# mLSTM cell phase: reorder state update and carried-state products on the tensor and vector engines, and move the head normalisation of early chunks to the scalar engine

A Trainium2 kernel in raw Bass, reviewed for correctness before it was run.

## The reference

~~~python
import math
import jax, jax.numpy as jnp
from jax import lax
import numpy as np
D_MODEL = 1024
BATCH = 1
SEQ = 512
DEPTH = 2
MIX_W = 768
XATT_HEADS = 4
XATT_DH = 64
XATT_W = XATT_HEADS * XATT_DH
MEM_LEN = 256
CONV_K = 3
ML_HEADS = 6
ML_DH = MIX_W // ML_HEADS
CHUNK = 128
D_IN_CONV = 3 * MIX_W + XATT_W
D_IN_MLSTM = 4 * MIX_W + 2 * ML_HEADS + XATT_W
N_CONV = (DEPTH + 1) // 2
N_MLSTM = DEPTH // 2
N_EXPERTS = 32
N_GROUPS = 8
EXPERTS_PER_GROUP = N_EXPERTS // N_GROUPS
TOP_K = 2
D_FF = 512
MOE_BLOCK = 128
ALPHA = (2.0 * DEPTH) ** 0.25
BETA = (8.0 * DEPTH) ** -0.25
LN_EPS = 1e-5
kernel_name = "hybrid_conv_mlstm_xattn_moe_deepnorm"
def layer_norm(x, g, b):
    xf = x.astype(jnp.float32)
    mu = jnp.mean(xf, axis=-1, keepdims=True)
    var = jnp.mean(jnp.square(xf - mu), axis=-1, keepdims=True)
    return ((xf - mu) * lax.rsqrt(var + LN_EPS) * g + b).astype(x.dtype)
def conv_mixer(x, w_in, conv_w):
    proj = x @ w_in
    bg = proj[..., :MIX_W]
    cg = proj[..., MIX_W:2 * MIX_W]
    xin = proj[..., 2 * MIX_W:3 * MIX_W]
    q_mem = proj[..., 3 * MIX_W:]
    u = cg * xin
    seq = u.shape[1]
    up = jnp.pad(u, ((0, 0), (CONV_K - 1, 0), (0, 0)))
    c = (conv_w[0] * up[:, 0:seq] + conv_w[1] * up[:, 1:seq + 1] + conv_w[2] * up[:, 2:seq + 2])
    return bg * c, q_mem
def mlstm_cell(q, k, v, log_i, log_f):
    nb, nh, seq, dh = q.shape
    nc = seq // CHUNK
    q = q.reshape(nb, nh, nc, CHUNK, dh)
    k = k.reshape(nb, nh, nc, CHUNK, dh)
    v = v.reshape(nb, nh, nc, CHUNK, dh)
    log_i = log_i.reshape(nb, nh, nc, CHUNK)
    log_f = log_f.reshape(nb, nh, nc, CHUNK)
    b = jnp.cumsum(log_f, axis=-1)
    g = b[..., -1]
    a = g[..., None] - b + log_i
    def step(carry, inp):
        c_st, n_st, m_st = carry
        kc, vc, ac, gc = inp
        m_new = jnp.maximum(gc + m_st, ac.max(-1))
        decay = jnp.exp(gc + m_st - m_new)
        w = jnp.exp(ac - m_new[..., None])
        c_new = decay[..., None, None] * c_st + jnp.einsum('bhl,bhld,bhle->bhde', w, kc, vc)
        n_new = decay[..., None] * n_st + jnp.einsum('bhl,bhld->bhd', w, kc)
        return (c_new, n_new, m_new), (c_st, n_st, m_st)
    init = (jnp.zeros((nb, nh, dh, dh), jnp.float32),
            jnp.zeros((nb, nh, dh), jnp.float32),
            jnp.zeros((nb, nh), jnp.float32))
    xs = (jnp.moveaxis(k, 2, 0), jnp.moveaxis(v, 2, 0), jnp.moveaxis(a, 2, 0), jnp.moveaxis(g, 2, 0))
    _, (c_prev, n_prev, m_prev) = lax.scan(step, init, xs)
    c_prev = jnp.moveaxis(c_prev, 0, 2)
    n_prev = jnp.moveaxis(n_prev, 0, 2)
    m_prev = jnp.moveaxis(m_prev, 0, 2)
    causal = jnp.tril(jnp.ones((CHUNK, CHUNK), dtype=bool))
    d = jnp.where(causal, b[..., :, None] - b[..., None, :] + log_i[..., None, :], -jnp.inf)
    inter = b + m_prev[..., None]
    m_t = jnp.maximum(d.max(-1), inter)
    s = jnp.einsum('bhcld,bhcsd->bhcls', q, k) * jnp.exp(d - m_t[..., None])
    w_inter = jnp.exp(inter - m_t)
    num = (jnp.einsum('bhcls,bhcsd->bhcld', s, v)
           + w_inter[..., None] * jnp.einsum('bhcld,bhcde->bhcle', q, c_prev))
    den = s.sum(-1) + w_inter * jnp.einsum('bhcld,bhcd->bhcl', q, n_prev)
    h = num / jnp.maximum(jnp.abs(den), jnp.exp(-m_t))[..., None]
    return h.reshape(nb, nh, seq, dh)
def mlstm_mixer(x, w_in, gate_b, norm_g):
    nb, seq, _ = x.shape
    proj = x @ w_in
    o0 = 4 * MIX_W
    def heads(t):
        return t.reshape(nb, seq, ML_HEADS, ML_DH).transpose(0, 2, 1, 3).astype(jnp.float32)
    q = heads(proj[..., 0:MIX_W])
    k = heads(proj[..., MIX_W:2 * MIX_W]) * (ML_DH ** -0.5)
    v = heads(proj[..., 2 * MIX_W:3 * MIX_W])
    o_gate = proj[..., 3 * MIX_W:4 * MIX_W]
    log_i = (proj[..., o0:o0 + ML_HEADS] + gate_b[:ML_HEADS]).astype(jnp.float32).transpose(0, 2, 1)
    log_f = jax.nn.log_sigmoid((proj[..., o0 + ML_HEADS:o0 + 2 * ML_HEADS]
                                + gate_b[ML_HEADS:]).astype(jnp.float32)).transpose(0, 2, 1)
    q_mem = proj[..., o0 + 2 * ML_HEADS:]
    h = mlstm_cell(q, k, v, log_i, log_f)
    mu = jnp.mean(h, axis=-1, keepdims=True)
    var = jnp.mean(jnp.square(h - mu), axis=-1, keepdims=True)
    h = ((h - mu) * lax.rsqrt(var + LN_EPS)).transpose(0, 2, 1, 3).reshape(nb, seq, MIX_W)
    h = (h * norm_g).astype(x.dtype)
    return jax.nn.sigmoid(o_gate) * h, q_mem
def cross_attention(q_mem, mem, w_kv):
    nb, seq, _ = q_mem.shape
    kv = mem @ w_kv
    k = kv[..., :XATT_W].reshape(nb, -1, XATT_HEADS, XATT_DH)
    v = kv[..., XATT_W:].reshape(nb, -1, XATT_HEADS, XATT_DH)
    q = q_mem.reshape(nb, seq, XATT_HEADS, XATT_DH)
    s = jnp.einsum('bshd,bmhd->bhsm', q, k).astype(jnp.float32) * (XATT_DH ** -0.5)
    p = jax.nn.softmax(s, axis=-1).astype(v.dtype)
    return jnp.einsum('bhsm,bmhd->bshd', p, v).reshape(nb, seq, XATT_W)
def grouped_moe(x2, router_w, router_b, w_gate, w_up, w_down):
    n_tok, d = x2.shape
    scores = jax.nn.sigmoid((x2 @ router_w).astype(jnp.float32))
    sel = (scores + router_b).reshape(n_tok, N_GROUPS, EXPERTS_PER_GROUP)
    group_score = lax.top_k(sel, TOP_K)[0].sum(-1)
    _, g_idx = lax.top_k(group_score, 1)
    in_group = jnp.take_along_axis(sel, g_idx[:, :, None], axis=1)[:, 0]
    _, local = lax.top_k(in_group, TOP_K)
    expert = g_idx * EXPERTS_PER_GROUP + local
    gates = jnp.take_along_axis(scores, expert, axis=1)
    gates = gates / gates.sum(-1, keepdims=True)
    n_asg = n_tok * TOP_K
    e_flat = expert.reshape(n_asg)
    tok_flat = jnp.repeat(jnp.arange(n_tok, dtype=jnp.int32), TOP_K)
    g_flat = gates.reshape(n_asg)
    counts = jax.ops.segment_sum(jnp.ones((n_asg,), jnp.int32), e_flat, num_segments=N_EXPERTS)
    padded = (counts + MOE_BLOCK - 1) // MOE_BLOCK * MOE_BLOCK
    pad_end = jnp.cumsum(padded)
    pad_start = pad_end - padded
    start = jnp.cumsum(counts) - counts
    order = jnp.argsort(e_flat)
    e_sorted = e_flat[order]
    dest = pad_start[e_sorted] + (jnp.arange(n_asg, dtype=jnp.int32) - start[e_sorted])
    n_rows = ((n_asg + MOE_BLOCK - 1) // MOE_BLOCK + N_EXPERTS) * MOE_BLOCK
    n_blocks = n_rows // MOE_BLOCK
    tok_buf = jnp.zeros((n_rows,), jnp.int32).at[dest].set(tok_flat[order])
    gate_buf = jnp.zeros((n_rows,), x2.dtype).at[dest].set(g_flat[order].astype(x2.dtype))
    block_start = jnp.arange(n_blocks, dtype=jnp.int32) * MOE_BLOCK
    block_expert = jnp.clip(jnp.searchsorted(pad_end, block_start, side='right'), 0, N_EXPERTS - 1)
    xb = x2[tok_buf].reshape(n_blocks, MOE_BLOCK, d)
    def expert_block(args):
        xblk, e = args
        h = jax.nn.silu(xblk @ w_gate[e]) * (xblk @ w_up[e])
        return h @ w_down[e]
    yb = lax.map(expert_block, (xb, block_expert)).reshape(n_rows, d)
    return jnp.zeros_like(x2).at[tok_buf].add(yb * gate_buf[:, None])
def setup_inputs(seed: int = 0) -> dict:
    key = jax.random.key(seed)
    ks = jax.random.split(key, 20)
    f32 = jnp.float32
    nrm = lambda k, s, sc: jax.random.normal(k, s, f32) * sc
    gate_i = nrm(ks[5], (N_MLSTM, ML_HEADS), 0.1)
    gate_f = jax.random.uniform(ks[6], (N_MLSTM, ML_HEADS), f32, 3.0, 6.0)
    return {
        "x": nrm(ks[0], (BATCH, SEQ, D_MODEL), 1.0),
        "mem": nrm(ks[1], (BATCH, MEM_LEN, D_MODEL), 1.0),
        "conv_w_in": nrm(ks[2], (N_CONV, D_MODEL, D_IN_CONV), D_MODEL ** -0.5),
        "conv_w": nrm(ks[3], (N_CONV, CONV_K, MIX_W), CONV_K ** -0.5),
        "mlstm_w_in": nrm(ks[4], (N_MLSTM, D_MODEL, D_IN_MLSTM), D_MODEL ** -0.5),
        "mlstm_gate_b": jnp.concatenate([gate_i, gate_f], axis=-1),
        "mlstm_norm_g": 1.0 + nrm(ks[7], (N_MLSTM, MIX_W), 0.02),
        "w_kv_mem": nrm(ks[8], (DEPTH, D_MODEL, 2 * XATT_W), D_MODEL ** -0.5),
        "w_out": nrm(ks[9], (DEPTH, MIX_W + XATT_W, D_MODEL), (MIX_W + XATT_W) ** -0.5 * BETA),
        "ln1_g": 1.0 + nrm(ks[10], (DEPTH, D_MODEL), 0.02),
        "ln1_b": nrm(ks[11], (DEPTH, D_MODEL), 0.02),
        "ln2_g": 1.0 + nrm(ks[12], (DEPTH, D_MODEL), 0.02),
        "ln2_b": nrm(ks[13], (DEPTH, D_MODEL), 0.02),
        "router_w": nrm(ks[14], (D_MODEL, N_EXPERTS), D_MODEL ** -0.5),
        "router_b": nrm(ks[15], (N_EXPERTS,), 0.01),
        "w_gate": nrm(ks[16], (DEPTH, N_EXPERTS, D_MODEL, D_FF), D_MODEL ** -0.5),
        "w_up": nrm(ks[17], (DEPTH, N_EXPERTS, D_MODEL, D_FF), D_MODEL ** -0.5),
        "w_down": nrm(ks[18], (DEPTH, N_EXPERTS, D_FF, D_MODEL), D_FF ** -0.5 * BETA),
    }
def reference(x, mem, conv_w_in, conv_w, mlstm_w_in, mlstm_gate_b, mlstm_norm_g, w_kv_mem, w_out,
              ln1_g, ln1_b, ln2_g, ln2_b, router_w, router_b, w_gate, w_up, w_down):
    nb, seq, d = x.shape
    for i in range(DEPTH):
        j = i // 2
        if i % 2 == 0:
            h_loc, q_mem = conv_mixer(x, conv_w_in[j], conv_w[j])
        else:
            h_loc, q_mem = mlstm_mixer(x, mlstm_w_in[j], mlstm_gate_b[j], mlstm_norm_g[j])
        h_mem = cross_attention(q_mem, mem, w_kv_mem[i])
        y = jnp.concatenate([h_loc, h_mem], axis=-1) @ w_out[i]
        x = layer_norm(ALPHA * x + y, ln1_g[i], ln1_b[i])
        m = grouped_moe(x.reshape(nb * seq, d), router_w, router_b,
                        w_gate[i], w_up[i], w_down[i]).reshape(nb, seq, d)
        x = layer_norm(ALPHA * x + m, ln2_g[i], ln2_b[i])
    return x
_drawn_inputs = setup_inputs
def setup_inputs(seed=0):
    import zlib
    import numpy as np
    out = dict(_drawn_inputs(seed))
    spreads = {}
    factors = {'mlstm_norm_g': 3.743}
    for name, (base, spread) in spreads.items():
        noise = np.random.default_rng([zlib.crc32(name.encode()), seed]).standard_normal(out[name].shape)
        drawn = base * np.exp(spread * noise) if base else spread * noise
        out[name] = __import__('jax').numpy.asarray(drawn.astype(out[name].dtype))
    for name, factor in factors.items():
        out[name] = (out[name] * factor).astype(out[name].dtype)
    return out
~~~

## The kernel before

This version passed the check below.

Parts that the change does not touch are left out, as marked.

~~~python
import concourse.bass as bass
from concourse import mybir
from contextlib import ExitStack
F32 = mybir.dt.float32
F32R = mybir.dt.float32r
BF16 = mybir.dt.bfloat16
I32 = mybir.dt.int32
U32 = mybir.dt.uint32
ALU = mybir.AluOpType
ACT = mybir.ActivationFunctionType
AX = mybir.AxisListType
P = 128
D_MODEL = 1024
SEQ = 512
DEPTH = 2
MIX_W = 768
XATT_HEADS = 4
XATT_DH = 64
XATT_W = XATT_HEADS * XATT_DH
MEM_LEN = 256
ML_HEADS = 6
ML_DH = MIX_W // ML_HEADS
CHUNK = 128
N_CHUNKS = SEQ // CHUNK
N_EXPERTS = 32
N_GROUPS = 8
PER_GROUP = N_EXPERTS // N_GROUPS
D_FF = 512
ALPHA = (2.0 * DEPTH) ** 0.25
LN_EPS = 1e-5
TT = SEQ // P
KT = D_MODEL // P
MT = MEM_LEN // P
BLK = 64
RING = 3
W_UNIT = 4096
W_EXP = 3 * W_UNIT
UNITS = 3 * RING + 1
STREAM = [("gu", 0, 0), ("gu", 0, 1)]
# ... lines 40 to 42 left out
SLOTS = 128
BIG = 1e30
SMALLS = 352
GATE_ROWS = 96 + ML_HEADS
PLACE = (0, 1, 2, 5, 4, 6, 8, 7, 3, 9)
EARLY = (0, 0)
HALVED = 2
# ... lines 50 to 58 left out
def build_trunk(nc, x, xT_in, memT_in, conv_slabs, conv_qm, mlstm_w_in, smalls, w_kv_mem, w_out,
                ln1_g, ln1_b, ln2_g, ln2_b, w_pack, out):
    ctx = ExitStack()
    with ctx:
        phase_sems = []
        def sb(name, shape, dt=F32, at=ctx):
            return at.enter_context(nc.sbuf_tensor(name, shape, dt))
        def sem(name, at=ctx):
            if at is ctx:
                return ctx.enter_context(nc.semaphore(name))
            handle = nc.alloc_semaphore(name=name)
# ... lines 70 to 111 left out
        bank = [ctx.enter_context(nc.psum_tensor(f"bank{i}", [P, 512], F32)) for i in range(8)]
# ... lines 113 to 115 left out
        x1_dram = [nc.dram_tensor(f"x1_rows_{l}", [2 * SEQ, D_MODEL // 2], F32, kind="Internal").ap()
                   for l in range(DEPTH)]
        x2_dram = nc.dram_tensor("x2_rows", [SEQ, D_MODEL], F32, kind="Internal").ap()
        top_dram = nc.dram_tensor("top_rows", [N_CHUNKS, ML_HEADS * P], F32, kind="Internal").ap()
# ... lines 120 to 157 left out
        class Attention:
# ... lines 159 to 165 left out
            def scores(self, j, t):
                return self.banks[j][t // 2][:, (t % 2) * 256:(t % 2) * 256 + 256]
            def pe(self, pe, step, p):
                rows = [slice(64 * j, 64 * j + 64) for j in range(2)]
                if step == "S":
                    if p:
                        pe.wait_ge(self.copied, 4 * p)
# ... lines 173 to 176 left out
                    last.then_inc(self.scored, 1)
                elif step == "T":
                    pe.wait_ge(self.normed, 2 * p + 2)
                    for j in range(2):
# ... lines 181 to 185 left out
                else:
# ... lines 187 to 194 left out
                    last.then_inc(self.valued, 1)
            def dve(self, dve, step, p):
                if step == "S":
                    dve.wait_ge(self.scored, p + 1)
                    if p:
# ... lines 200 to 208 left out
                    for j in range(2):
                        dve.wait_ge(self.exped, 2 * p + j + 1)
                        dve_chain.then(nc.vector.reciprocal(self.inv[:, 4 * j:4 * j + 4], self.total[:, 4 * j:4 * j + 4]))
                        nc.vector.tensor_tensor(self.probs[:, 4 * j:4 * j + 4, :], self.probs[:, 4 * j:4 * j + 4, :],
                                                self.inv[:, 4 * j:4 * j + 4].unsqueeze(2).broadcast_to([P, TT, MEM_LEN]),
                                                ALU.mult).then_inc(self.normed, 1)
                elif step == "T":
                    if p:
                        dve.wait_ge(self.valued, p)
# ... lines 218 to 221 left out
                else:
                    dve.wait_ge(self.valued, p + 1)
                    nc.vector.tensor_copy(headsT[:, 6 + p, :], bank[5][:, :]).then_inc(self.out, 1)
            def act(self, act, step, p):
                if step != "S":
                    return
                act.wait_ge(self.maxed, p + 1)
# ... lines 229 to 247 left out
        def conv_blocks(ph, pad, onehot, ln_rows):
# ... lines 249 to 280 left out
            UB = 3
# ... lines 282 to 560 left out
        def out_blocks(l, ph, mem_l, pad, ln_rows, conv, xgT0, ln2_rows, xturned, xcopied, stored, indexed):
# ... lines 562 to 580 left out
            CODE_BANK, FIRST_BANK, T_BANK, GW_BANK = bank[1], bank[2:4], bank[6:8], bank[6]
            CODES, PICKED, POS_AT = 2 + PER_GROUP, N_EXPERTS + N_GROUPS, 256
# ... lines 583 to 809 left out
            def out_dve(dve):
                then = dve_chain.then
                V = nc.vector
# ... lines 813 to 937 left out
        def expert_phase(l, mem_l):
# ... lines 939 to 941 left out
            with ph:
# ... lines 943 to 976 left out
                X_BANK, H_BANK, GU_BANK, Y_BANK, ACC = bank[0], bank[1], bank[2:4], bank[4:6], bank[6:8]
                LN_BANK = (bank[7], bank[5])
# ... lines 979 to 981 left out
                LAST = N_EXPERTS - 1
# ... lines 983 to 991 left out
                with nc.Block() as block:
# ... lines 993 to 1285 left out
                    def _(dve):
                        dve_chain.bind(dve)
                        then = dve_chain.then
                        V = nc.vector
# ... lines 1290 to 1389 left out
        def later_blocks(l, ph, x1_rows, to_rows, ln_g, ln_b, scattered, acc_read):
# ... lines 1391 to 1409 left out
            again, scaled, var_ready, std_ready, normed, put = (
                s(n) for n in ("again", "scaled", "var", "std", "normed", "put"))
            def turns(eng, step, begin=None, before=None, after=None):
                top = eng.value_load(most_rows[0:1, 0:1], min_val=0, max_val=SEQ)
                with eng.If(top > BLK):
                    if before:
                        before()
                    with eng.Fori(0, SEQ // BLK) as b:
                        with eng.If(top > b * BLK):
                            if begin:
                                begin(b)
                            with eng.Fori(0, N_EXPERTS) as e:
                                step(e, b * N_EXPERTS + e, b)
                            eng.nop()
                        with eng.Else():
# ... lines 1425 to 1430 left out
            def later_sp(sp):
                def before():
                    for i in range(3):
                        sp.wait_ge(scattered[i], 16 * len(range(i, N_GROUPS, 3)))
                    for t in range(TT):
                        sp.dma_start(x_sb[:, t, :], x1_rows[t * P:(t + 1) * P, :]).then_inc(again, 16)
                def step(e, n, b):
                    sp.wait_ge(y_done, n + 1)
                    for h, done in ((0, in_gu1), (1, in_gu1), (2, in_dn1)):
                        sp.dma_start(unit(3 + h), w_pack[l, bass.ds(e, 1), h].rearrange("o p x -> p (o x)")).then_inc(done, 16)
                def after():
# ... lines 1442 to 1444 left out
                    sp.wait_ge(put, 16 * TT)
                turns(sp, step, before=before, after=after)
            def later_pool(pool):
                def step(e, n, b):
                    pool.wait_ge(xturned, n + 1)
                    pool.wait_ge(code_read, n + 1)
                    nc.gpsimd.tensor_tensor(rows_idx, idx, no_rows, ALU.add).then_inc(indexed, 1)
                    pool.drain()
                    nc.gpsimd.indirect_dma_start(xg, None, x1_dram[l],
                                                 bass.IndirectOffsetOnAxis(ap=rows_idx, axis=0)).then_inc(gathered, 16)
                turns(pool, step)
            def later_pe(pe):
                def before():
                    pe.wait_ge(acc_read, N_GROUPS)
                    for free in (y_done, xturned, combined):
                        pe.sem_inc(free, 1)
                def step(e, n, b):
                    pe.wait_ge(marked, n + 1)
                    for h in range(2):
# ... lines 1464 to 1502 left out
                    for t in range(TT):
# ... lines 1504 to 1507 left out
                        last.then_inc(combined, 1)
                turns(pe, step, before=before)
            def later_act(act):
                def step(e, n, b):
                    act.wait_ge(gu_done, n + 1)
                    nc.scalar.activation(silu, bank[2][:, 0:256], ACT.Silu).then_inc(activated, 1)
                def after():
                    for t in range(TT):
                        std_of_tile(act, t, var_ready, std_ready)
                turns(act, step, after=after)
            def later_dve(dve):
                V = nc.vector
# ... lines 1520 to 1526 left out
                def begin(b):
                    V.tensor_scalar(later_rows, later_rows, float(BLK), None, ALU.add).then_inc(moved, 1)
                def step(e, n, b):
                    col = lambda a: a[:, :, bass.ds(e, 1)].broadcast_to([P, TT, BLK])
                    dve.wait_ge(moved, b + 1)
                    dve.wait_ge(combined, 4 * n + 1)
                    V.tensor_tensor(mark, col(pos_or_none), later_rows.unsqueeze(1).broadcast_to([P, TT, BLK]),
                                    ALU.is_equal).then_inc(marked, 1)
                    dve.wait_ge(marked, n + 1)
                    V.tensor_tensor(gated, mark, col(gate_of_expert), ALU.mult).then_inc(gated_half, 1)
                    dve.wait_ge(gated_half, n + 1)
                    V.tensor_scalar(gated2[:, :, 0, :], gated, 1.0 / ALPHA, None, ALU.mult)
# ... lines 1539 to 1561 left out
                def after():
                    for t in range(TT):
# ... lines 1564 to 1576 left out
                        V.scalar_tensor_tensor(x, x, m[:, 2:3], ln_b, ALU.mult, ALU.add).then_inc(normed, 1)
                turns(dve, step, begin, before, after)
            return later_sp, later_pool, later_pe, later_act, later_dve
        def mlstm_phase():
            ph = ExitStack()
            ph.callback(end_phase)
            HD = ML_DH + 1
            with ph:
# ... lines 1585 to 1588 left out
                kT = take(3072, 3072).rearrange("p (h s) -> p h s", h=ML_HEADS)
                v_aug = take(6144, TT * ML_HEADS * HD).rearrange("p (t h d) -> p t h d", t=TT, h=ML_HEADS)
                probsT = take(9240, 2048).rearrange("p (m t) -> p m t", m=2 * MT)
                top_row, total_row = R1[0:ML_HEADS, 11288:11800], sb("top_next", [ML_HEADS, 1 + 2 * N_CHUNKS], at=ph)
# ... lines 1593 to 1600 left out
                cell = lambda i, n: R0[:, 4096 + i * 784:4096 + i * 784 + ML_HEADS * n].rearrange("p (h d) -> p h d", h=ML_HEADS)
                S, kw, qC, state = cell(1, P), cell(2, P), cell(3, HD), cell(4, HD)
                ex_late = sb("ex_late", [P, 2, ML_HEADS * P], at=ph)
                ex_rows = [take(9240 + ML_HEADS * P * c, ML_HEADS * P) if c < 2 else ex_late[:, c - 2, :] for c in range(N_CHUNKS)]
# ... lines 1605 to 1616 left out
                shift6 = [sb(f"shift6_{i}", [P, ML_HEADS], at=ph) for i in range(2)]
                decay = pos_or_none[:, :, :].rearrange("p t e -> p (t e)")[:, 0:ML_HEADS * N_CHUNKS].rearrange(
                    "p (h c) -> p h c", h=ML_HEADS)
                consts, cols_read = s("consts"), s("cols_read")
# ... lines 1621 to 1634 left out
                IN_CELL = len(pieces) - 1
# ... lines 1636 to 1683 left out
                with nc.Block() as block:
                    @block.gpsimd
                    def _(pool):
# ... lines 1687 to 1689 left out
                        then(nc.gpsimd.affine_select(out=row_sel[:, :, :], in_=row_sel[:, :, :], compare_op=ALU.not_equal,
                                                     fill=1.0, base=0, pattern=[[-1, ML_HEADS], [0, P]], channel_multiplier=1))
                        then(nc.gpsimd.memset(v_aug[:, :, :, ML_DH:HD], 1.0))
                        nc.gpsimd.memset(decay_out[:, :], 0.0).then_inc(consts, 1)
                    @block.sync
# ... lines 1695 to 1835 left out
                    def _(dve):
                        dve_chain.bind(dve)
                        then = dve_chain.then
                        V = nc.vector
                        m = 0
                        for st in split_script:
# ... lines 1842 to 1856 left out
                            elif kind == "cols":
                                dve.wait_ge(cols_turned, 1)
                                V.tensor_copy(cols[:, :, :].rearrange("p c x -> p (c x)"), bank[7][:, :])
                                V.tensor_copy(decay[:, :, :].rearrange("p h c -> p (h c)"),
                                              bank[5][:, 0:ML_HEADS * N_CHUNKS]).then_inc(cols_read, 1)
                            elif kind == "W":
# ... lines 1863 to 1908 left out
                cell_phase(ph, locals_of=dict(qT=qT, kT=kT, v_aug=v_aug, ogate=ogate, row_sel=row_sel, cols=cols, top_row=top_row,
                                              ex=ex, S=S, kw=kw, qC=qC, state=state, den=den, stat6=stat6, mv6=mv6, std6=std6, shift6=shift6,
                                              att_w=att_w, att_w_raw=att_w_raw, att_hi=att_hi, att_half=att_half, in_att_w=in_att_w,
                                              decay=decay, hh=hh, split_in_cell=(IN_CELL, raw_weights(None, IN_CELL)[0][0])))
        def cell_phase(ph, locals_of):
            d = locals_of
            qT, kT, v_aug, ogate, row_sel, cols, top_row = (d[n] for n in ("qT", "kT", "v_aug", "ogate", "row_sel", "cols", "top_row"))
            ex, S, kw, qC, state, den = (d[n] for n in ("ex", "S", "kw", "qC", "state", "den"))
            stat6, mv6, std6, shift6, decay, hh = (d[n] for n in ("stat6", "mv6", "std6", "shift6", "decay", "hh"))
            att_w, att_w_raw, att_hi, att_half, in_att_w = (d[n] for n in ("att_w", "att_w_raw", "att_hi", "att_half", "in_att_w"))
            HD = ML_DH + 1
# ... lines 1920 to 1924 left out
            weighed = s("weighed")
            k_turned, k_weighed, inter, intra, added = s("k_turned"), s("k_weighed"), s("inter"), s("intra"), s("added")
            updated, state_ready, var6, std_done = s("updated"), s("state_ready"), s("var6"), s("std_done")
            h_ready, h_turned, h_out, inter_read = s("h_ready"), s("h_turned"), s("h_out"), s("inter_read")
            scored, shifted, normed6 = s("scored"), s("shifted"), s("normed6")
            att_w_hi, att_w_lo = s("att_w_hi"), s("att_w_lo")
            turned_into = lambda c: pair(6 if c == N_CHUNKS - 1 else 4, P)
            third = lambda w: bank[6][:, 0:3 * w].rearrange("p (h d) -> p h d", h=3)
            pair = lambda b, w: [bank[b + i][:, 0:3 * w].rearrange("p (h d) -> p h d", h=3) for i in range(2)]
            W_COL, EM_COL, WS_COL = 0, 64, 96
            with nc.Block() as block:
# ... lines 1936 to 1946 left out
                def _(pe):
# ... lines 1948 to 1953 left out
                                pe.wait_ge(o_out, c)
                            if c == 0 and k == 6:
                                pe.wait_ge(w_lo, 1)
                            hi, lo = (by_2(a)[:, k % 2, :] for a in o_half[k // 2])
                            z = slice(c * P, (c + 1) * P)
                            for w, xh in ((hi, x_hi), (hi, x_lo), (lo, x_hi)):
                                last = nc.tensor.matmul(bank[7][:, :], xh[:, k, z], w, start=(k == 0 and w is hi and xh is x_hi),
                                                        stop=(k == KT - 1 and w is lo))
                            if k == KT - 1:
                                last.then_inc(o_done, 1)
                    def front(c, fill):
                        z = slice(c * P, (c + 1) * P)
                        open_gates(fill)
                        if c:
                            pe.wait_ge(state_ready, c)
                        for h in range(ML_HEADS):
                            last = nc.tensor.matmul(pair(2, P)[h // 3][:, h % 3, :], kT[:, h, z], qT[:, h, z], start=True, stop=True)
                        last.then_inc(scored, 1)
                        if c < N_CHUNKS - 1:
                            if c:
                                pe.wait_ge(k_weighed, c)
                            for h in range(ML_HEADS):
                                last = nc.tensor.transpose(pair(0, P)[h // 3][:, h % 3, :], kT[:, h, z], ident[:, :])
                            last.then_inc(k_turned, 1)
                    def turn_out(c):
                        pe.wait_ge(h_ready, c + 1)
                        if c < N_CHUNKS - 1:
                            pe.wait_ge(added, 2 * min(c + 2, N_CHUNKS))
                        for h in range(ML_HEADS):
                            if c == N_CHUNKS - 1 and h == 3:
                                last.then_inc(h_turned, 1)
                                pe.wait_ge(h_ready, c + 2)
                                pe.wait_ge(o_out, N_CHUNKS)
                            last = nc.tensor.transpose(turned_into(c)[h // 3][:, h % 3, :], hh[c % 2][:, h, :], ident[:, :])
                        last.then_inc(h_turned, 1)
                    def attended(j, tiles):
                        for t in tiles:
                            h_hi, h_lo = att_hi[j][:, t * P:(t + 1) * P], att_half[1][:, j, t * P:(t + 1) * P]
                            for i, (a, w) in enumerate(((h_hi, att_w[0]), (h_lo, att_w[0]), (h_hi, att_w[1]))):
                                nc.tensor.matmul(bank[t][:, :], a, w[:, j, :], start=(j == 0 and i == 0), stop=False)
                    def with_state(c, i):
                        pe.wait_ge(state_ready, c)
                        if 2 * c - 2 + i:
                            pe.wait_ge(inter_read, 2 * c - 2 + i)
                        for j in range(3):
                            last = nc.tensor.matmul(third(HD)[:, j, :], qT[:, 3 * i + j, c * P:(c + 1) * P], state[:, 3 * i + j, :],
                                                    start=True, stop=True)
                        last.then_inc(inter, 1)
                    def within(c):
                        pe.wait_ge(weighed, c + 1)
                        if c:
                            pe.wait_ge(added, 2 * c)
                        if c >= 2:
                            pe.wait_ge(h_out, 2 * (c - 1))
                        for h in range(ML_HEADS):
                            last = nc.tensor.matmul(pair(4, HD)[h // 3][:, h % 3, :], S[:, h, :], v_aug[:, c, h, :],
                                                    start=True, stop=True)
                        last.then_inc(intra, 1)
                    def update(c):
                        pe.wait_ge(k_weighed, c + 1)
                        pe.wait_ge(weighed, c + 1)
                        for h in range(ML_HEADS):
                            last = nc.tensor.matmul(pair(2, HD)[h // 3][:, h % 3, :], kw[:, h, :], v_aug[:, c, h, :],
                                                    start=True, stop=True)
                        last.then_inc(updated, 1)
                    front(0, 0)
                    open_gates(6)
                    within(0)
                    update(0)
                    front(1, 0)
                    open_gates(2)
                    for c in range(1, N_CHUNKS - 1):
                        with_state(c, 0)
                        open_gates(2)
                        update(c)
                        within(c)
                        with_state(c, 1)
                        front(c + 1, 2)
                        open_gates(4)
                        turn_out(c - 1)
                    with_state(N_CHUNKS - 1, 0)
                    open_gates(4)
                    within(N_CHUNKS - 1)
                    with_state(N_CHUNKS - 1, 1)
                    open_gates(4)
                    pe.wait_ge(att_w_lo, 1)
                    pe.wait_ge(weighed, N_CHUNKS)
                    pe.wait_ge(k_weighed, N_CHUNKS - 1)
                    attended(0, range(TT))
                    attended(1, range(2))
                    turn_out(N_CHUNKS - 2)
                    pe.wait_ge(inter_read, 2 * N_CHUNKS - 2)
                    turn_out(N_CHUNKS - 1)
                    attended(1, range(2, TT))
                @block.scalar
                def _(act):
                    def write_out(c):
                        act.wait_ge(h_turned, c + 1)
                        for i in range(1 if c == N_CHUNKS - 1 else 2):
                            for j in range(3):
                                h = 3 * i + j
                                last = nc.scalar.mul(headsT[:, h, c * P:(c + 1) * P], turned_into(c)[i][:, j, :], norm_g_sb[:, h:h + 1])
                            last.then_inc(h_out, 1)
                    def normalise(c, step):
                        act.wait_ge(shifted, step)
                        for h in range(3, ML_HEADS):
                            last = nc.scalar.activation(hh[c % 2][:, h, :], hh[c % 2][:, h, :], ACT.Identity,
                                                        bias=shift6[c % 2][:, h:h + 1], scale=std6[c % 2][:, h:h + 1])
                        last.then_inc(normed6, 1)
                    def gate(c):
                        act.wait_ge(o_done, c + 1)
                        nc.scalar.activation(ogate[:, c, 256:768], bank[7][:, :], ACT.Sigmoid).then_inc(o_out, 1)
                    nc.scalar.copy(by_2(o_half[3][0]), last_raw).then_inc(w_hi, 1)
                    act.wait_ge(in_att_w, 16)
                    nc.scalar.copy(att_w[0][:, :, :], att_w_raw).then_inc(att_w_hi, 1)
                    for c in range(N_CHUNKS):
                        if c == N_CHUNKS - 1:
                            normalise(c - 1, 1)
                        gate(c)
                        if 0 < c < N_CHUNKS - 1:
                            write_out(c - 1)
                        act.wait_ge(var6, c + 1)
                        nc.scalar.activation(std6[c % 2][:, :], mv6[c % 2][:, :, 1], ACT.Sqrt, bias=eps_col[:, :]).then_inc(std_done, 1)
                    normalise(N_CHUNKS - 1, 2)
                    write_out(N_CHUNKS - 2)
                    write_out(N_CHUNKS - 1)
                @block.vector
                def _(dve):
                    dve_chain.bind(dve)
                    then = dve_chain.then
                    V = nc.vector
                    three = lambda a, i: a[:, 3 * i:3 * i + 3, :]
                    col = lambda c, kind, i, w: cols[:, c, kind + 3 * i:kind + 3 * i + 3].unsqueeze(2).broadcast_to([P, 3, w])
                    def weigh_keys(c):
                        dve.wait_ge(k_turned, c + 1)
                        if c:
                            dve.wait_ge(updated, c)
                        for i in range(2):
                            last = V.tensor_tensor(three(kw, i), pair(0, P)[i], col(c, WS_COL, i, P), ALU.mult)
                        last.then_inc(k_weighed, 1)
                    def weigh_scores(c):
                        dve.wait_ge(scored, c + 1)
                        if c:
                            dve.wait_ge(intra, c)
                        for i in range(2):
                            last = V.tensor_tensor(three(S, i), pair(2, P)[i], three(ex[c], i), ALU.mult)
                        last.then_inc(weighed, 1)
                    def sums_and_state(c):
                        for i in range(2):
                            if c:
                                dve.wait_ge(inter, 2 * c - 1 + i)
                                V.tensor_tensor(three(qC, i), third(HD), col(c, W_COL, i, HD), ALU.mult).then_inc(inter_read, 1)
                                dve.wait_ge(inter_read, 2 * c - 1 + i)
                            dve.wait_ge(intra, c + 1)
                            if c:
                                last = V.tensor_tensor(three(qC, i), pair(4, HD)[i], three(qC, i), ALU.add)
                            else:
                                last = V.tensor_copy(three(qC, i), pair(4, HD)[i])
                            last.then_inc(added, 1)
                        dve.wait_ge(added, 2 * c + 2)
                        if c < N_CHUNKS - 1:
                            dve.wait_ge(updated, c + 1)
                            for h in range(ML_HEADS):
                                new = pair(2, HD)[h // 3][:, h % 3, :]
                                if c:
                                    last = V.scalar_tensor_tensor(state[:, h, :], state[:, h, :], decay[:, h, c:c + 1], new,
                                                                  ALU.mult, ALU.add)
                                else:
                                    last = V.tensor_copy(state[:, h, :], new)
                            last.then_inc(state_ready, 1)
                    def divide(c):
                        dcol = qC[:, :, ML_DH]
                        then(V.scalar_tensor_tensor(den[:, :], dcol, -1.0, dcol, ALU.mult, ALU.max))
                        then(V.tensor_tensor(den[:, :], den[:, :], cols[:, c, EM_COL:EM_COL + ML_HEADS], ALU.max))
                        then(V.reciprocal(den[:, :], den[:, :]))
                        if c >= 2:
                            dve.wait_ge(h_turned, c - 1)
                        then(V.tensor_tensor(hh[c % 2][:, :, :], qC[:, :, 0:ML_DH], den[:, :].unsqueeze(2).broadcast_to([P, ML_HEADS, ML_DH]),
                                             ALU.mult))
                        for h in range(ML_HEADS):
                            last = V.bn_stats(stat6[:, h, :], hh[c % 2][:, h, :])
                        then(last)
                        for h in range(ML_HEADS):
                            last = V.bn_aggr(mv6[c % 2][:, h, :], stat6[:, h, :])
                        last.then_inc(var6, 1)
                    def invert(c):
                        dve.wait_ge(std_done, c + 1)
                        then(V.reciprocal(std6[c % 2][:, :], std6[c % 2][:, :]))
                    def normalise(c, heads):
                        x = hh[c % 2]
                        for h in heads:
                            last = V.tensor_scalar(x[:, h, :], x[:, h, :], mv6[c % 2][:, h, 0:1], std6[c % 2][:, h:h + 1], ALU.subtract, ALU.mult)
                        then(last)
                    def open_heads(c, a, b):
                        dve.wait_ge(o_out, c + 1)
                        V.tensor_tensor(hh[c % 2][:, a:b, :], hh[c % 2][:, a:b, :],
                                        ogate[:, c, :].rearrange("p (h d) -> p h d", h=ML_HEADS)[:, a:b, :],
                                        ALU.mult).then_inc(h_ready, 1)
                    def norm(c):
                        invert(c)
                        normalise(c, range(ML_HEADS))
                        open_heads(c, 0, ML_HEADS)
                    def set_shift(c):
                        invert(c)
                        V.scalar_tensor_tensor(shift6[c % 2][:, :], mv6[c % 2][:, :, 0], -1.0, std6[c % 2][:, :],
                                               ALU.mult, ALU.mult).then_inc(shifted, 1)
                    def norm_last_two():
                        c = N_CHUNKS - 1
                        normalise(c - 1, range(3))
                        dve.wait_ge(normed6, 1)
                        open_heads(c - 1, 0, ML_HEADS)
                        set_shift(c)
                        normalise(c, range(3))
                        open_heads(c, 0, 3)
                        dve.wait_ge(normed6, 2)
                        open_heads(c, 3, ML_HEADS)
                        dve.wait_ge(h_turned, c + 2)
                        for j in range(3):
                            V.tensor_scalar(headsT[:, 3 + j, c * P:(c + 1) * P], turned_into(c)[1][:, j, :], norm_g_sb[:, 3 + j:4 + j],
                                            None, ALU.mult)
                    weigh_keys(0)
                    weigh_scores(0)
                    dve.wait_ge(w_hi, 1)
                    V.tensor_tensor(by_2(o_half[3][1]), last_raw, by_2(o_half[3][0]), ALU.subtract).then_inc(w_lo, 1)
                    dve.wait_ge(att_w_hi, 1)
                    V.tensor_tensor(att_w[1][:, :, :], att_w_raw, att_w[0][:, :, :], ALU.subtract).then_inc(att_w_lo, 1)
                    for c in range(N_CHUNKS):
                        sums_and_state(c)
                        if c == N_CHUNKS - 1:
                            set_shift(c - 1)
                        elif c:
                            norm(c - 1)
                        if c < N_CHUNKS - 2:
                            weigh_keys(c + 1)
                        if c < N_CHUNKS - 1:
                            weigh_scores(c + 1)
                        divide(c)
                    norm_last_two()
        for l in range(DEPTH):
            route = ExitStack()
            expert_phase(l, route_memory(l, route))
            route.close()
            if l == 0:
                mlstm_phase()
_INS = ['x', 'xT', 'memT', 'conv_slabs', 'conv_qm', 'mlstm_w_in', 'smalls', 'w_kv_mem', 'w_out',
        'ln1_g', 'ln1_b', 'ln2_g', 'ln2_b', 'w_pack']
def kernel(**inputs):
    import numpy as _np
    import concourse.bacc as _bacc
    from concourse.bass_utils import run_bass_kernel_spmd as _run
    nc = _bacc.Bacc("TRN2", target_bir_lowering=False, num_devices=1, dynamic_dma_scratch_size=4096)
    given = {name: _np.asarray(a) for name, a in inputs.items()}
    def by_partition(a):
        return a.reshape(KT, P, -1).transpose(1, 0, 2)
    laid = {name: given[name] for name in ('x', 'ln1_g', 'ln1_b', 'ln2_g', 'ln2_b')}
    laid['xT'] = by_partition(given['x'][0].T).reshape(P, KT * SEQ)
    laid['memT'] = by_partition(given['mem'][0].T).reshape(P, KT * MEM_LEN)
    conv_w = by_partition(given['conv_w_in'][0])
    laid['conv_slabs'] = _np.stack([_np.stack([conv_w[:, :, j * MIX_W + f * P:j * MIX_W + (f + 1) * P] for j in (1, 2, 0)], axis=1)
                                    for f in range(MIX_W // P)]).reshape(MIX_W // P, P, 3 * KT * P)
    laid['conv_qm'] = conv_w[:, :, 3 * MIX_W:].reshape(P, KT * XATT_W)
    ml_w = by_partition(given['mlstm_w_in'][0])
    laid['mlstm_w_in'] = _np.concatenate([ml_w[:, :, 512 * i:512 * (i + 1)].reshape(P, KT * 512) for i in range(6)]
                                         + [ml_w[:, :, 4 * MIX_W:].reshape(P, -1)], axis=1)
    laid['w_kv_mem'] = _np.stack([_np.concatenate([by_partition(w[:, z:z + 256]).reshape(P, -1) for z in (0, 256)], axis=1)
                                  for w in given['w_kv_mem']])
    laid['w_out'] = _np.stack([by_partition(w).reshape(P, KT, 2, 512).transpose(0, 2, 1, 3).reshape(P, -1) for w in given['w_out']])
    small = _np.zeros((P, SMALLS), _np.float32)
    small[:, 0:256] = by_partition(given['router_w']).reshape(P, -1)
    small[:, 256:288] = given['router_b'][None, :]
    small[:, 288:306] = given['conv_w'][0].reshape(3, MIX_W // P, P).transpose(2, 0, 1).reshape(P, -1)
    small[:, 306:312] = given['mlstm_norm_g'][0].reshape(ML_HEADS, P).T
    for j in range(2):
        small[32 * j:32 * j + ML_HEADS, 312] = given['mlstm_gate_b'][0][j * ML_HEADS:(j + 1) * ML_HEADS]
    for i, name in enumerate(('ln1_g', 'ln1_b')):
        at = 320 + DEPTH * KT * i
        small[:, at:at + DEPTH * KT] = given[name].reshape(DEPTH, KT, P).transpose(2, 0, 1).reshape(P, -1)
    laid['smalls'] = small
    pack = _np.empty((DEPTH, N_EXPERTS, 3, P, W_UNIT), _np.float32)
    gu = pack[:, :, 0:2].reshape(DEPTH, N_EXPERTS, 2, P, 4, 2, 2, 256)
    for m, name in enumerate(('w_gate', 'w_up')):
        w = _np.asarray(inputs[name]).reshape(DEPTH, N_EXPERTS, 2, 4, P, 2, 256)
        gu[:, :, :, :, :, :, m] = w.transpose(0, 1, 2, 4, 3, 5, 6)
    w = _np.asarray(inputs['w_down']).reshape(DEPTH, N_EXPERTS, 2, 2, P, D_MODEL)
    pack[:, :, 0:2] = gu.reshape(DEPTH, N_EXPERTS, 2, P, W_UNIT)
    pack[:, :, 2] = w.transpose(0, 1, 4, 2, 3, 5).reshape(DEPTH, N_EXPERTS, P, W_UNIT)
    laid['w_pack'] = pack
    arrays, args = {}, []
    for name in _INS:
        a = _np.ascontiguousarray(laid[name])
        arrays[f"in_{name}"] = a
        args.append(nc.dram_tensor(f"in_{name}", a.shape, mybir.dt.from_np(a.dtype), kind="ExternalInput").ap())
    out = nc.dram_tensor("out", (1, SEQ, D_MODEL), F32, kind="ExternalOutput").ap()
    build_trunk(nc, *args, out)
    r = _run(nc, [arrays], core_ids=[0])
    return r.results[0]["out"]
~~~

## The change

The recurrent state is the critical chain of the chunked mLSTM cell, so the state update is issued before the within-chunk product, and the vector engine forms the next state before it adds up the numerators. The weighting of the carried-state product is split out: its first half now runs at the end of the previous chunk, between the division and the statistics. The scalar engine takes over the normalisation of all six heads for chunks 0 and 1 as `Identity` with a scale and a shift, as it already did for half the heads of the last two chunks.

~~~diff
--- before.py
+++ after.py
@@ -2017,18 +2017,18 @@
                                                     start=True, stop=True)
                         last.then_inc(updated, 1)
                     front(0, 0)
                     open_gates(6)
+                    update(0)
                     within(0)
-                    update(0)
                     front(1, 0)
                     open_gates(2)
                     for c in range(1, N_CHUNKS - 1):
                         with_state(c, 0)
                         open_gates(2)
                         update(c)
+                        with_state(c, 1)
                         within(c)
-                        with_state(c, 1)
                         front(c + 1, 2)
                         open_gates(4)
                         turn_out(c - 1)
                     with_state(N_CHUNKS - 1, 0)
@@ -2053,11 +2053,11 @@
                             for j in range(3):
                                 h = 3 * i + j
                                 last = nc.scalar.mul(headsT[:, h, c * P:(c + 1) * P], turned_into(c)[i][:, j, :], norm_g_sb[:, h:h + 1])
                             last.then_inc(h_out, 1)
-                    def normalise(c, step):
-                        act.wait_ge(shifted, step)
-                        for h in range(3, ML_HEADS):
+                    def normalise(c, heads):
+                        act.wait_ge(shifted, c + 1)
+                        for h in heads:
                             last = nc.scalar.activation(hh[c % 2][:, h, :], hh[c % 2][:, h, :], ACT.Identity,
                                                         bias=shift6[c % 2][:, h:h + 1], scale=std6[c % 2][:, h:h + 1])
                         last.then_inc(normed6, 1)
                     def gate(c):
@@ -2067,15 +2067,17 @@
                     act.wait_ge(in_att_w, 16)
                     nc.scalar.copy(att_w[0][:, :, :], att_w_raw).then_inc(att_w_hi, 1)
                     for c in range(N_CHUNKS):
                         if c == N_CHUNKS - 1:
-                            normalise(c - 1, 1)
+                            normalise(c - 1, range(3, ML_HEADS))
                         gate(c)
                         if 0 < c < N_CHUNKS - 1:
                             write_out(c - 1)
                         act.wait_ge(var6, c + 1)
                         nc.scalar.activation(std6[c % 2][:, :], mv6[c % 2][:, :, 1], ACT.Sqrt, bias=eps_col[:, :]).then_inc(std_done, 1)
-                    normalise(N_CHUNKS - 1, 2)
+                        if c < N_CHUNKS - 2:
+                            normalise(c, range(ML_HEADS))
+                    normalise(N_CHUNKS - 1, range(3, ML_HEADS))
                     write_out(N_CHUNKS - 2)
                     write_out(N_CHUNKS - 1)
                 @block.vector
                 def _(dve):
@@ -2097,31 +2099,31 @@
                             dve.wait_ge(intra, c)
                         for i in range(2):
                             last = V.tensor_tensor(three(S, i), pair(2, P)[i], three(ex[c], i), ALU.mult)
                         last.then_inc(weighed, 1)
-                    def sums_and_state(c):
+                    def weigh_state(c, i):
+                        dve.wait_ge(inter, 2 * c - 1 + i)
+                        V.tensor_tensor(three(qC, i), third(HD), col(c, W_COL, i, HD), ALU.mult).then_inc(inter_read, 1)
+                    def sums(c):
+                        dve.wait_ge(intra, c + 1)
                         for i in range(2):
                             if c:
-                                dve.wait_ge(inter, 2 * c - 1 + i)
-                                V.tensor_tensor(three(qC, i), third(HD), col(c, W_COL, i, HD), ALU.mult).then_inc(inter_read, 1)
                                 dve.wait_ge(inter_read, 2 * c - 1 + i)
-                            dve.wait_ge(intra, c + 1)
-                            if c:
                                 last = V.tensor_tensor(three(qC, i), pair(4, HD)[i], three(qC, i), ALU.add)
                             else:
                                 last = V.tensor_copy(three(qC, i), pair(4, HD)[i])
                             last.then_inc(added, 1)
                         dve.wait_ge(added, 2 * c + 2)
-                        if c < N_CHUNKS - 1:
-                            dve.wait_ge(updated, c + 1)
-                            for h in range(ML_HEADS):
-                                new = pair(2, HD)[h // 3][:, h % 3, :]
-                                if c:
-                                    last = V.scalar_tensor_tensor(state[:, h, :], state[:, h, :], decay[:, h, c:c + 1], new,
-                                                                  ALU.mult, ALU.add)
-                                else:
-                                    last = V.tensor_copy(state[:, h, :], new)
-                            last.then_inc(state_ready, 1)
+                    def next_state(c):
+                        dve.wait_ge(updated, c + 1)
+                        for h in range(ML_HEADS):
+                            new = pair(2, HD)[h // 3][:, h % 3, :]
+                            if c:
+                                last = V.scalar_tensor_tensor(state[:, h, :], state[:, h, :], decay[:, h, c:c + 1], new,
+                                                              ALU.mult, ALU.add)
+                            else:
+                                last = V.tensor_copy(state[:, h, :], new)
+                        last.then_inc(state_ready, 1)
                     def divide(c):
                         dcol = qC[:, :, ML_DH]
                         then(V.scalar_tensor_tensor(den[:, :], dcol, -1.0, dcol, ALU.mult, ALU.max))
                         then(V.tensor_tensor(den[:, :], den[:, :], cols[:, c, EM_COL:EM_COL + ML_HEADS], ALU.max))
@@ -2129,8 +2131,9 @@
                         if c >= 2:
                             dve.wait_ge(h_turned, c - 1)
                         then(V.tensor_tensor(hh[c % 2][:, :, :], qC[:, :, 0:ML_DH], den[:, :].unsqueeze(2).broadcast_to([P, ML_HEADS, ML_DH]),
                                              ALU.mult))
+                    def spread_of(c):
                         for h in range(ML_HEADS):
                             last = V.bn_stats(stat6[:, h, :], hh[c % 2][:, h, :])
                         then(last)
                         for h in range(ML_HEADS):
@@ -2148,25 +2151,21 @@
                         dve.wait_ge(o_out, c + 1)
                         V.tensor_tensor(hh[c % 2][:, a:b, :], hh[c % 2][:, a:b, :],
                                         ogate[:, c, :].rearrange("p (h d) -> p h d", h=ML_HEADS)[:, a:b, :],
                                         ALU.mult).then_inc(h_ready, 1)
-                    def norm(c):
-                        invert(c)
-                        normalise(c, range(ML_HEADS))
-                        open_heads(c, 0, ML_HEADS)
                     def set_shift(c):
                         invert(c)
                         V.scalar_tensor_tensor(shift6[c % 2][:, :], mv6[c % 2][:, :, 0], -1.0, std6[c % 2][:, :],
                                                ALU.mult, ALU.mult).then_inc(shifted, 1)
                     def norm_last_two():
                         c = N_CHUNKS - 1
                         normalise(c - 1, range(3))
-                        dve.wait_ge(normed6, 1)
+                        dve.wait_ge(normed6, c)
                         open_heads(c - 1, 0, ML_HEADS)
                         set_shift(c)
                         normalise(c, range(3))
                         open_heads(c, 0, 3)
-                        dve.wait_ge(normed6, 2)
+                        dve.wait_ge(normed6, c + 1)
                         open_heads(c, 3, ML_HEADS)
                         dve.wait_ge(h_turned, c + 2)
                         for j in range(3):
                             V.tensor_scalar(headsT[:, 3 + j, c * P:(c + 1) * P], turned_into(c)[1][:, j, :], norm_g_sb[:, 3 + j:4 + j],
@@ -2177,18 +2176,28 @@
                     V.tensor_tensor(by_2(o_half[3][1]), last_raw, by_2(o_half[3][0]), ALU.subtract).then_inc(w_lo, 1)
                     dve.wait_ge(att_w_hi, 1)
                     V.tensor_tensor(att_w[1][:, :, :], att_w_raw, att_w[0][:, :, :], ALU.subtract).then_inc(att_w_lo, 1)
                     for c in range(N_CHUNKS):
-                        sums_and_state(c)
+                        if c:
+                            weigh_state(c, 1)
+                        if c < N_CHUNKS - 1:
+                            next_state(c)
+                            if c:
+                                set_shift(c - 1)
+                        sums(c)
                         if c == N_CHUNKS - 1:
                             set_shift(c - 1)
                         elif c:
-                            norm(c - 1)
+                            dve.wait_ge(normed6, c)
+                            open_heads(c - 1, 0, ML_HEADS)
                         if c < N_CHUNKS - 2:
                             weigh_keys(c + 1)
                         if c < N_CHUNKS - 1:
                             weigh_scores(c + 1)
                         divide(c)
+                        if c < N_CHUNKS - 1:
+                            weigh_state(c + 1, 0)
+                        spread_of(c)
                     norm_last_two()
         for l in range(DEPTH):
             route = ExitStack()
             expert_phase(l, route_memory(l, route))
~~~

## The check

The check is the build for the chip, then a run in the instruction-level simulator with its race detector on. The run must end, and the outputs must be finite and agree with the reference within bounds. The ways it can end:

A. it passes
B. a data race: two accesses to the same memory (SBUF, PSUM or DRAM) that nothing orders, a PSUM bank conflict among them
C. a semaphore race: a wait that different increments can meet, or an increment or clear that is not ordered with a wait and can change what the wait sees
D. deadlock or hang: instructions wait on each other for ever, whether the build finds the cycle, the simulator stops, or the run times out
E. NaN or inf turns up in an output or on the way
F. wrong values: finite, but they differ from the reference by more than the check allows
G. a read of memory that was never written or still holds another tile's data, or an access out of bounds
H. the build refuses the kernel: no space, an operand or instruction that the hardware rules do not allow, or a check of the builder such as low-precision accumulation
I. the chip stops the program with an error

## The review, before the run

Trip counts use `N_CHUNKS` = 4. "c" is the chunk.

**Deadlock, the largest risk.** The scalar engine now blocks inside its loop at `act.wait_ge(shifted, c + 1)`, and later gates and `write_out` queue behind it.
- `normalise(0)` needs `set_shift(0)`, which the vector engine reaches in trip 1 after `weigh_state(1, 1)` and `next_state(1)`.
- Those need `inter` = 2 and `updated` = 2. The tensor engine gets there needing `o_out` ≥ 1, `state_ready` ≥ 1, `k_weighed` ≥ 2, `weighed` ≥ 2 and `inter_read` ≥ 1, besides `w_lo` ≥ 1, which the vector engine raises before its loop. `gate(0)` precedes the blocking wait, and the rest come from vector trip 0.
- `normalise(1)` needs `inter` = 4 and `updated` = 3. These need `o_out` ≥ 2 from `gate(1)`, which is issued earlier in the same scalar trip.
- `within(2)` needs `h_out` ≥ 2. `write_out(0)` also stands before `normalise(1)`.
- `within(3)` needs `h_out` ≥ 4 from scalar trip 2, which has no in-loop normalisation.
- `weigh_state(c + 1, 0)` at the end of a vector trip needs `inter` = 2c+1. For c = 1 and 2 that lies behind `turn_out(c - 1)`, whose `h_ready` ≥ c and `added` ≥ 2c+2 come earlier in the same vector trip.
- `open_gates` still totals 6+2, 2+2+4, 2+2+4, 4+4 = 32 steps.

No cycle was found.

**Semaphore counts.**
- `shifted`: `set_shift` runs for 0, 1, 2 and 3, one increment each. The waits are for 1 to 4.
- `normed6`: four scalar `normalise` calls. The vector engine waits for 1, 2, then `c` = 3 and `c + 1` = 4.
- `inter_read`: six increments in the order (1,0), (1,1), (2,0), (2,1), (3,0), (3,1). This matches `2 * c - 2 + i` on the tensor engine.
- `h_ready` still ends at 5 and `added` at 8.
- Each of these has a single incrementing engine.

**PSUM.**
- Bank 6: each `with_state` waits for the read of the previous half.
- Banks 2 and 3: `update(c)` waits `weighed` ≥ c+1, and `front(c+1)` waits `state_ready` ≥ c+1. Moving `update(0)` before `within(0)` loses nothing, because `update` carries its own waits.
- Banks 4 and 5: `within(c)` waits `added` ≥ 2c and, from c = 2, `h_out` ≥ 2(c-1). `turn_out(c-1)` waits `added` ≥ 2c+2.
- Banks 0, 1 and 7 keep their guards.

**SBUF reuse.**
- `state`: `next_state(c)` overwrites it only after `weigh_state(c, 1)` has waited for `inter` = 2c, so both tensor reads are finished.
- `qC`: `weigh_state(c+1, 0)` overwrites heads 0 to 2 while chunk c is still being normalised. The last reader is the `hh` multiply in `divide`, which sits inside `then(...)`. `spread_of` reads `hh` and `stat6`, not `qC`.
- `sums(c)` reads `qC` after `dve.wait_ge(inter_read, 2 * c - 1 + i)`.
- `S` and `kw`: the `intra` and `updated` guards are unchanged.
- `hh[c % 2]`: the scalar write in place follows `shifted`, hence follows `bn_stats`. `open_heads` waits `normed6`. `divide(c)` waits `h_turned` ≥ c-1.
- `shift6` and `mv6` alternate. Their second use comes after `normed6` ≥ 1 (slot 0) and ≥ 2 (slot 1).
- `std6`: the Sqrt of chunk c+2 waits `var6` ≥ c+3, which the vector engine raises after seeing `normed6` ≥ c+1.
- `stat6`: `set_shift(c-1)` waits `std_done` ≥ c before `spread_of(c)`, so the earlier `bn_aggr` is complete.

**Uninitialised reads.** `state` is first written by `next_state(0)`, before `with_state(1, 0)`. For c = 0, `sums` copies, so `qC` is fully written before `divide`.

**Numerics.** `x*inv - mean*inv` replaces `(x - mean)*inv` for chunks 0 and 1. With mean and spread of similar size over 128 entries, the extra error is around fp32 rounding. The same form already passed on half the heads of chunks 2 and 3. A router near-tie could flip, but this is unlikely.

**Build.** No new buffers or operand shapes. `norm` is removed together with its only caller. `Identity` was already in use here.

The least trusted place is the scalar loop's blocking `normalise(c, range(ML_HEADS))`, together with the early `weigh_state(c + 1, 0)`. Both close under the trace. The left-out sync block could hold a wait on a changed count, but the visible code gives no sign of one.

A 92%, B 2%, C 1%, D 2%, E 0.5%, F 1.5%, G 0.5%, H 0.4%, I 0.1%.

Forecast: A

## The result

The version passed the check. It also gave the right result on a Trainium2 chip.

## Which parts matter

Each of these was run through the same check:

- the change without its part at lines 2163 to 2168 (from `dve.wait_ge(normed6, 1)`) of the kernel before: failed with a data race ("RaceCondition: Single-core race (core 0) / READ(qmT1) without proper synchronization with prior op WRITE(qmT1) which is Activation instruction #310, but this READ is only synchronized with Activation instructions through #309. / Prior Instruction I-6767 : ACT Activation wait:S[p5_shifted]>=3 out=[dt.float32@qmT1_set+384:[[1024, 128], [1, 128]]] in=[dt.float32@qmT1_set+384:[[1024, 128], [1, 128]], dt.float32@shift6_0_set+3:[[6, 128], [1, 1]], dt.float32@std6_0_set+3:[[6, 128], [1, 1]], 0] func=ActivationFunctionType.Identity ")

## Why

**The counted completion `normed6`.** This is the one place that a run decides. Before the change the scalar engine called `normalise` twice, so `normed6` ended at 2. Now it calls it four times, for chunks 0, 1, 2 and 3, in that order. The vector engine waits for 1 and 2 through `dve.wait_ge(normed6, c)` in trips 1 and 2. It then waits for 3 and 4 in `norm_last_two`, where c is 3: `dve.wait_ge(normed6, c)` and `dve.wait_ge(normed6, c + 1)`.

With the old thresholds 1 and 2 left in `norm_last_two`, chunks 0 and 1 have already met both waits. `open_heads(c - 1, 0, ML_HEADS)` can then read heads 3 to 5 of chunk 2 while the scalar engine still rewrites them. The run without that part failed in this way. The prior write waits `S[p5_shifted]>=3`, which is chunk 2 under `act.wait_ge(shifted, c + 1)`. It starts at `+384`, which is head 3 of 128 columns, and it reads `shift6_0`. The report shows one race. What the second old threshold would have done to chunk 3 by itself was not run.

**The blocking scalar loop.** `normalise(c, range(ML_HEADS))` for chunk 0 stands before `gate(1)` in scalar order, and for chunk 1 before `gate(2)`.
- Chunk 0 waits for `set_shift(0)` in vector trip 1, behind `next_state(1)`. The tensor engine reaches `update(1)` with only `gate(0)` done, so nothing there depends on the blocked scalar engine.
- Chunk 1 waits for `set_shift(1)` in vector trip 2. The tensor work before it needs `gate(1)`, which the scalar engine has issued by then. `within(2)` needs `h_out` at 2, and `write_out(0)` also precedes `normalise(1)`.

**The early `weigh_state(c + 1, 0)`.** It needs `inter` at 2c+1. For c of 1 and 2, the tensor engine issues that product after `turn_out(c - 1)`, which waits for `h_ready` at c. In vector trip c, `open_heads(c - 1, 0, ML_HEADS)` comes first, so the count is there. With `weigh_state` placed before `open_heads` in code, the vector engine would wait on `inter` while the tensor engine stood at `turn_out` waiting on that later `open_heads`: a deadlock (not run).

**Reuse of `qC`.** The early product overwrites heads 0 to 2. Their last reader for the old chunk is the `hh` multiply, which is inside `then(...)` in `divide`. `spread_of` reads `hh` and `stat6`, not `qC`. Had the call stood before that multiply, the multiply would have scaled the next chunk's product in heads 0 to 2 (not run).

**`state` and PSUM.** For c of 1 and 2, `next_state(c)` follows `weigh_state(c, 1)`, whose wait for `inter` at 2c shows that both tensor reads of `state` are finished. Bank 6 is guarded by `pe.wait_ge(inter_read, 2 * c - 2 + i)`. The six increments still come in the order (1,0), (1,1), (2,0), (2,1), (3,0), (3,1). `update(0)` carries its own waits, so it can stand before `within(0)`.

**`shift6` and `std6`.** Two slots alternate. The second use of slot 0 follows `normed6` at 1, and that of slot 1 follows it at 2.

**Numerics.** The scalar form adds a shift of minus mean times inverse spread. The earlier version already used it on half the heads of chunks 2 and 3. The check and the chip run both accepted it for chunks 0 and 1.

**Not settled.** Only one part was removed in a run. The deadlock, `qC`, `state` and bank arguments rest on reading the code. The body of `dve_chain.then` is in left-out lines. Nothing shown measures whether the reordering is faster.

## On a chip

The simulator's race detector judges the declared orderings, while the Trainium skill's page "VectorE: DVE Perf Modes" says that on trn2 a vector instruction can read a stale result of the vector instruction before it unless a semaphore or similar separates them. The new vector order has such pairs, for example in `set_shift` the product that reads `std6` right after the `reciprocal` of `invert`, covered by `then(...)`. The chip run gave the right result, which agrees with this but shows only the timing of that run.

## The review in hindsight

The review forecast A, and the check passed. The deciding step was the count: "`normed6`: four scalar `normalise` calls. The vector engine waits for 1, 2, then `c` = 3 and `c + 1` = 4." The run without the raised thresholds raced at exactly this place, so that line carried real weight. The review did not say what the old thresholds would have allowed, and it named the blocking scalar loop and the early `weigh_state(c + 1, 0)` as the least trusted places. Both closed under its trace.

One step was told too briefly. For `normalise(1)` it cites "`gate(1)`, which is issued earlier in the same scalar trip". It does not add that `gate(1)` itself stands behind `normalise(0)`. The first bullet on `normalise(0)` closes that link, so the conclusion holds.

## What to carry to other kernels

When a change adds increments to a counting semaphore, recount every wait on it, those in later code included. A threshold that was right for two increments can be met early once there are four, and the wait then no longer orders the access it guarded: in the run with the old thresholds left in, that gave a data race on the buffer it used to protect. Do the recount by listing the increments in issue order beside the waits, with the trip numbers filled in.
